# A change to a kernel

A Trainium2 kernel in raw Bass. Each change is traced through the code before it is run; then its result is given, and at the end why.

## The inputs

From the reference program:

~~~python
D_MODEL = 2048
BATCH = 1
SEQ = 256
DEPTH = 2
N_EVEN = (DEPTH + 1) // 2
N_ODD = DEPTH // 2
Q_BLOCK = 128
EPS = 1e-6
NEG_INF = -1e30
NSA_HEADS = 8
NSA_KV_HEADS = 2
NSA_GROUP = NSA_HEADS // NSA_KV_HEADS
NSA_HEAD_DIM = 128
CMP_LEN = 32
CMP_STRIDE = 16
CMP_HIDDEN = 256
SLC_LEN = 64
SLC_TOPN = 16
WINDOW = 512
MLA_HEADS = 8
MLA_Q_RANK = 512
MLA_KV_RANK = 512
MLA_NOPE = 128
MLA_ROPE = 64
MLA_V = 128
ROPE_THETA = 10000.0
FOX_HEADS = 16
FOX_HEAD_DIM = D_MODEL // FOX_HEADS
REL_BUCKETS = 32
REL_MAX_DIST = 4096
FFN_HIDDEN = ((8 * D_MODEL + 2) // 3 + 255) // 256 * 256
EVEN_SPLITS = (NSA_HEADS * NSA_HEAD_DIM, 3 * 2 * NSA_KV_HEADS * NSA_HEAD_DIM, 3 * NSA_HEADS,
               MLA_Q_RANK, MLA_KV_RANK, MLA_ROPE)
EVEN_IN = sum(EVEN_SPLITS)
EVEN_MIX = NSA_HEADS * NSA_HEAD_DIM + MLA_HEADS * MLA_V
FOX_SPLITS = (D_MODEL, D_MODEL, D_MODEL, FOX_HEADS, D_MODEL)
FOX_IN = sum(FOX_SPLITS)
kernel_name = 'hybrid_nsa_mla_fox_trunk'
~~~

The reference program's inputs, by name, type and shape:

~~~text
x: float32 [1, 256, 2048]
c: float32 [1, 2048]
positions: int32 [1, 256]
rel_bias: float32 [32, 8]
ada_w: float32 [2, 2048, 12288]
ada_b: float32 [2, 12288]
norm_mix: float32 [2, 2048]
norm_ffn: float32 [2, 2048]
ffn_w1: float32 [2, 2048, 5632]
ffn_w3: float32 [2, 2048, 5632]
ffn_w2: float32 [2, 5632, 2048]
even_w_in: float32 [1, 2048, 3672]
even_w_out: float32 [1, 2048, 2048]
nsa_gate_b: float32 [1, 24]
nsa_cmp_pos_k: float32 [1, 32, 128]
nsa_cmp_w1_k: float32 [1, 4096, 256]
nsa_cmp_w2_k: float32 [1, 256, 128]
nsa_cmp_pos_v: float32 [1, 32, 128]
nsa_cmp_w1_v: float32 [1, 4096, 256]
nsa_cmp_w2_v: float32 [1, 256, 128]
mla_q_norm: float32 [1, 512]
mla_w_uq: float32 [1, 512, 1536]
mla_kv_norm: float32 [1, 512]
mla_w_ukv: float32 [1, 512, 2048]
fox_w_in: float32 [1, 2048, 8208]
fox_w_out: float32 [1, 2048, 2048]
fox_f_b: float32 [1, 16]
fox_q_norm: float32 [1, 128]
fox_k_norm: float32 [1, 128]
final_norm: float32 [2048]
~~~

## The kernel

This version passes the check below. Parts that the changes do not touch are left out, as marked.

~~~python
from contextlib import ExitStack
import numpy as np
import concourse.bass as bass
import concourse.mybir as mybir
F32, F32R, BF16, I32 = mybir.dt.float32, mybir.dt.float32r, mybir.dt.bfloat16, mybir.dt.int32
ALU, ACT, AX = mybir.AluOpType, mybir.ActivationFunctionType, mybir.AxisListType
P, T, D, FF = 128, 256, 2048, 5632
KT = D // P
EPS, NEG = 1e-6, -1e30
RING = 4
SH1, SC1, G1, SH2, SC2, G2 = range(6)
# ... lines 12 to 18 stand in the diff
ADA_APART = (1, SH1)
ADA_BEFORE = dict(zip([v for v in ADA_DONE if v != ADA_APART][1:], [v for v in ADA_DONE if v != ADA_APART]))
BUCKET_FROM = [1, 2, 3, 4, 5, 6, 7, 8, 9, 10, 11, 12, 13, 14, 15, 16, 23, 32, 46, 64, 91, 128, 182, 256,
               363, 512, 725, 1024, 1449, 2048, 2897]
C_ID, C_UT, C_ONE, C_NEG, C_THR, C_INV, C_CM, C_CN = 0, 128, 256, 384, 512, 513, 545, 575
C_ALL = 605
V_C, V_MIX, V_FFN, V_QN, V_KVN, V_FQ, V_FK, V_PK = 0, 16, 48, 80, 84, 88, 89, 90
V_PV, V_ADA = 122, 154
def constants():
    c = np.zeros((P, C_ALL), np.float32)
    i = np.arange(P)
    c[:, C_ID:C_ID + P] = np.eye(P)
    c[:, C_UT:C_UT + P] = i[:, None] <= i[None, :]
    c[:, C_ONE:C_ONE + P] = 1.0
    c[:, C_NEG:C_NEG + P] = np.where(i[None, :] > i[:, None], NEG, 0.0)
    c[:, C_THR] = np.tile(np.array([NEG] + BUCKET_FROM, np.float32), 4)
    c[:, C_INV:C_INV + 32] = np.float32(10000.0) ** (-np.arange(32, dtype=np.float32) / np.float32(32))
    end = np.arange(N_CMP) * CMP_STRIDE + CMP_LEN - 1
    for tb in range(2):
        seen = end[None, :] <= (i + P * tb)[:, None]
        c[:, C_CM + 15 * tb:C_CM + 15 * tb + 15] = seen
        c[:, C_CN + 15 * tb:C_CN + 15 * tb + 15] = np.where(seen, 0.0, NEG)
    return c
class Unit:
    def __init__(self, kind, s, n, w_before, a_before, r_before, src=None, nk=0, cols=0, kt0=0, vec=None, kt=0):
        self.kind, self.s, self.n, self.w_before, self.a_before, self.r_before = kind, s, n, w_before, a_before, r_before
        self.src, self.nk, self.cols, self.kt0, self.vec, self.kt = src, nk, cols, kt0, vec, kt
        if kind == "a":
            self.vec, self.kt = ADA_ORDER[n]
class Chunk:
    def __init__(self, name, i, units, buf, before):
        self.name, self.i, self.units, self.buf, self.before = name, i, units, buf, before
        self.w = [u for u in units if u.kind == "w"]
# ... lines 52 to 55 left out
    def tick(self, ins, key, by=1):
# ... lines 57 to 64 left out
class Plan:
# ... lines 66 to 69 left out
    def unit(self, kind, **kw):
        u = Unit(kind, self.s, {"w": self.w, "a": self.a, "r": self.r}[kind], self.w, self.a, self.r, **kw)
        self.s += 1
        self.w += kind == "w"
        self.a += kind == "a"
        self.r += kind == "r"
        self.kinds.append(kind)
        return u
    def chunk(self, name, i, weights, ada=0, buf=None, early=()):
        units, done = [], 0
        for j, (src, nk, cols, kt0) in enumerate(weights):
            units.append(early[j] if j < len(early) else self.unit("w", src=src, nk=nk, cols=cols, kt0=kt0))
            while done < ada * (j + 1) // len(weights):
                units.append(self.unit("a"))
# ... lines 84 to 88 left out
class Up:
    def __init__(self, plan, layer, part, first, n, ada):
        self.vec = ADA_ORDER[plan.a][0] if ada else None
        assert not ada or ADA_ORDER[plan.a][1] == 0
        self.layer, self.first, self.n, self.ada = layer, first, n, ada
        self.key = ("up", layer, part)
        self.peel = int(part == 0)
        self.na = 4 if ada else 0
        self.s0, self.w0, self.a0, self.before = plan.s, plan.w, plan.a, list(plan.last)
        self.pattern = []
        for j in range(8):
            self.pattern.append(("w", j))
            if ada and j >= 4:
                self.pattern.append(("a", j - 4))
        assert len(self.pattern) % RING == 0
        assert plan.kinds[-RING:] == ["w"] * RING
        for i in range(n):
            for kind, j in self.pattern:
                u = plan.unit(kind, nk=4, cols=512)
                if i == j == 0 and kind == "w":
                    self.unit0 = u
        plan.last = [self.key + ("gate",), self.key + ("up",)]
    def at(self, kind, j):
        return self.pattern.index((kind, j))
class Machine:
    def __init__(self, nc, t, ctx, known):
# ... lines 115 to 128 left out
        self.RAW = sb("RAW", [P, RING, 2048])
        self.WHI = sb("WHI", [P, 2, 2048], F32R)
        self.WLO = sb("WLO", [P, 2, 2048], F32R)
        ((self.AHI, self.ALO), (_, self.XG), (self.O, self.BF, self.W2C, self.HCT, self.KCT, self.VCN),
         (_, self.KN, self.KRT, self.RP)) = overlay(
            [("AHI", [P, KT, T], F32R), ("ALO", [P, KT, T], F32R)],
            [("XG_ROOM", [P, KT, T], F32), ("XG", [P, KT, T], F32)],
# ... lines 136 to 138 left out
        (self.GHI, self.GLO), (self.XT, self.CQH, self.CQL), (self.QN, self.QR), (self.KT_F, self.V_F) = overlay(
            [("GHI", [P, KT, T], F32R), ("GLO", [P, KT, T], F32R)],
# ... lines 141 to 158 left out
        self.COND = sb("COND", [P, KT])
        self.GS = sb("GS", [P, 4, KT])
        self.SHM = sb("SHM", [P, 4, KT])
        self.MD = sb("MD", [P, KT])
# ... lines 163 to 192 left out
        self.PS = ctx.enter_context(nc.psum_tensor("PS", [P, 8, 512], F32))
        self.ID, self.UT, self.ONE = (self.CON[:, c:c + P] for c in (C_ID, C_UT, C_ONE))
        self.raw_full = [ctx.enter_context(nc.semaphore(f"raw_full{i}")) for i in range(RING)]
        self.make_plan(t)
    def __getitem__(self, name):
        if name not in self.signals:
            self.signals[name] = Signal(self.ctx.enter_context(self.nc.semaphore(name)),
                                        self.known.get(name) if self.known else None)
        return self.signals[name]
    def acc(self, buf):
        return self.PS[:, 2 * buf:2 * buf + 2, :]
    def tps(self, k):
        return self.PS[:, 4 + 2 * k:6 + 2 * k, :].rearrange("p a (b t) -> p (a b) t", t=T)
    def x_turned(self, g):
        return self.PS[:, 2 * (g % 2):2 * (g % 2) + 2, :].rearrange("p a (b t) -> p (a b) t", t=T)
    def scaled_rows(self, g):
        return (self.ST, self.S2)[g % 2][:].rearrange("p a (b t) -> p (a b) t", t=T)
    def rows_key(self, c, tb):
        return c.key if tb else (c.key, 0)
    def adder(self, vec):
        return self.ACC2 if vec == ADA_APART else self.ACC
    def make_plan(self, t):
        plan = self.plan = Plan()
        def rows(w, cols, n, per=4, tiles=KT):
            return [(w[k * P:(k + per) * P, cols:cols + n].rearrange("(k p) n -> p k n", p=P), per, n, k)
                    for k in range(0, tiles, per)]
        win, wout, fin, fout = (t[n][0] for n in ("even_w_in", "even_w_out", "fox_w_in", "fox_w_out"))
        self.prologue, self.opening = [], []
        for kt in range(KT):
            if kt >= KT - 2:
# ... lines 223 to 229 stand in the diff
            (tuple(win[:, a:b].rearrange("(k p) n -> p k n", p=P) for a, b in ((2560, 2584), (3608, 3672))), KT, 88, 0)]))
        self.cmp_in = [[plan.unit("r", src=src, nk=nk, cols=cols, kt0=kt0) for src, nk, cols, kt0 in rows(t[n][0], 0, 256, per=8, tiles=32)]
                       for n in ("nsa_cmp_w1_k", "nsa_cmp_w1_v")]
        self.nsa_ada = [plan.unit("a") for _ in range(8)]
        self.mla_in = ([plan.chunk("mla", i, rows(t["mla_w_uq"][0], 384 * i, 384, tiles=4), 1) for i in range(4)]
                       + [plan.chunk("mla", 4 + i, rows(t["mla_w_ukv"][0], 512 * i, 512, tiles=4), 1) for i in range(4)])
        self.mla_ada = [plan.unit("a") for _ in range(8)]
        self.even_out = [plan.chunk("out0", i, rows(wout, 512 * i, 512), (3, 3, 2, 0)[i]) for i in range(4)]
        def ffn(layer, ada_up, ada_down):
            parts = []
            for k, (first, n) in enumerate(((0, 4), (4, 4), (8, 3))):
                up = Up(plan, layer, k, first, n, ada_up[k])
                down = []
                for i in range(4):
                    ws = [(t["ffn_w2"][layer][512 * (first + c):512 * (first + c + 1), 512 * i:512 * i + 512]
                           .rearrange("(k p) n -> p k n", p=P), 4, 512, 4 * ((c + 1) % n)) for c in range(n)]
                    down.append(plan.chunk(f"down{layer}{k}", i, ws, ada_down[k][i]))
                parts.append((up, down))
            return parts
        none = (0, 0, 0, 0)
        self.ffns = [ffn(0, (True, True, True), ((3, 3, 2, 0), (3, 3, 2, 0), (2, 1, 1, 0)))]
        self.fox_kind = [("q", 0), ("f", 0), ("k", 0), ("v", 0)] + [(kind, part) for part in (1, 2, 3) for kind in "qkv"]
        self.fox_at = {kp: s for s, kp in enumerate(self.fox_kind)}
        self.fox_in = [plan.chunk("fox", s, rows(fin, 3 * D, 16, per=KT) if kind == "f" else rows(fin, D * "qkv".index(kind) + 512 * part, 512), 1)
                       for s, (kind, part) in enumerate(self.fox_kind)]
        self.fox_g = [plan.chunk("fox_g", i, rows(fin, 3 * D + 16 + 512 * i, 512), (3, 2, 3, 2)[i], buf=(i + 1) % 2) for i in range(4)]
        self.fox_out = [plan.chunk("out1", i, rows(fout, 512 * i, 512), (3, 3, 3, 0)[i], buf=(i + 1) % 2) for i in range(4)]
# ... lines 257 to 263 stand in the diff
        self.norm_of = {"out0": 1, "down02": 2, "out1": 3, "down12": "final"}
        order = [("even_in", i) for i in range(7)] + [("cmp", 0), ("cmp", 1)]
        order += [("mla", i) for i in range(6)] + [("rope", i) for i in range(3)] + [("mla", 6), ("mla", 7)] + [("even_o", g) for g in range(4)]
        for layer in range(2):
            order += [("norm", 2 * layer + 1, g) for g in range(4)]
            for k in range(3):
                order += [("up", layer, k), ("up", layer, k, "last")]
            if layer == 0:
                order += [("norm", 2, g) for g in range(4)] + [("fox", s) for s, (kind, _) in enumerate(self.fox_kind) if kind in "qk"]
                order += [("fox_g", i) for i in range(4)]
        self.before_batch = dict(zip(order[1:], order[:-1]))
    def freed_by(self, key):
        name, i = key[0], key[1]
        if name == "even_in":
            return ("st_copied", key) if i < 3 else ("nv_ready", key) if i < 5 else ("st_ready", key) if i < 7 else ("gk_kept", key)
        if name == "up":
            return ("silu_done", key) if key[-1] == "gate" else ("st_ready", key[:3] + ("last",))
        if name == "mla":
            return ("heads_kept", key)
        if name == "fox":
            return ({"q": "st_ready", "k": "st_ready", "v": "heads_kept", "f": "fz_ready"}[self.fox_kind[i][0]], key)
        if name == "fox_g":
            return ("og_ready", key)
        if name == "cmp":
# ... lines 288 to 294 stand in the diff
        if key[0] == "norm":
            return ("tf_ready", key + (None,))
        if key in (("even_in", 5), ("even_in", 6)):
            return ("tf_ready", key)
        if key[0] in ("even_o", "up", "fox_g"):
            return ("lo_split", key)
        return ("t_read", key)
    def w_view(self, tile, u):
        return tile[:, (u.s if tile is self.RAW else u.n) % (RING if tile is self.RAW else 2), 0:u.nk * u.cols]
def flat(tile):
    return tile.rearrange("p a b -> p (a b)")
def sync_program(block, nc, t, out, m):
    @block.sync
    def _(sp):
        kinds = m.plan.kinds
        def load(u):
            if u.s >= RING:
                if kinds[u.s - RING] == "r":
                    sp.wait_ge(m["row_used"].sem, u.r_before - sum(k == "r" for k in kinds[u.s - RING + 1:u.s]))
                elif kinds[u.s - RING] == "w":
                    sp.wait_ge(m["lo_ready"].sem, u.w_before - sum(k == "w" for k in kinds[u.s - RING + 1:u.s]))
                else:
                    sp.wait_ge(m["ada_used"].sem, u.a_before - sum(k == "a" for k in kinds[u.s - RING + 1:u.s]))
            slot, full = u.s % RING, m.raw_full[u.s % RING]
            if u.src is None:
                (layer, seg), kt = u.vec, u.kt
                sp.dma_start(m.RAW[:, slot, :], t["ada_w"][layer][P * kt:P * kt + P, D * seg:D * seg + D]).then_inc(full, 16)
                return
            dst = m.w_view(m.RAW, u).rearrange("p (k n) -> p k n", n=u.cols)
# ... lines 324 to 332 left out
        def load_up(up):
            w1, w3 = t["ffn_w1"][up.layer], t["ffn_w3"][up.layer]
            layer, seg = up.vec or (0, 0)
            def turn(i, first):
                for j, (kind, n) in enumerate(up.pattern):
                    held, k = up.pattern[j - RING]
                    ago = j < RING
                    if first and ago:
                        sp.wait_ge(m["lo_ready"].sem, up.w0 - (RING - 1 - j))
# ... lines 342 to 345 left out
                    slot = (up.s0 + j) % RING
                    if kind == "a":
                        at = slice(P * n, P * n + P) if first else bass.ds(i * (4 * P) + P * n, P)
                        sp.dma_start(m.RAW[:, slot, :], t["ada_w"][layer][at, D * seg:D * seg + D]).then_inc(m.raw_full[slot], 16)
                    else:
                        at = slice(512 * up.first, 512 * up.first + 512) if first else bass.ds(i * 512 + 512 * up.first, 512)
                        src = (w1 if n < 4 else w3)[512 * (n % 4):512 * (n % 4) + 512, at]
                        sp.dma_start(m.RAW[:, slot, :].rearrange("p (k n) -> p k n", n=512),
# ... lines 354 to 358 left out
        for u in m.prologue[:RING]:
# ... lines 360 to 362 left out
        for u in m.prologue[RING:]:
            load(u)
        for c in m.even_in:
            for u in c.units:
                if u not in m.opening:
# ... lines 368 to 395 left out
def gpsimd_program(block, nc, t, out, m):
    @block.gpsimd
    def _(pool):
        m["zeroed"].tick(pool.memset(m.RBS, 0.0), "shifted")
        m["zeroed"].tick(pool.memset(m.TBL, 0.0), "table")
        rows = [t["ada_b"][layer:layer + 1, D * seg:D * seg + D] for layer, seg in ((0, G1), (0, G2), (1, G1), (1, G2))]
# ... lines 402 to 407 left out
        pool.wait_ge(m["ada_sum"].sem, m["ada_sum"].at(((1, G2), 3)))
        m["gain_full"].tick(pool.dma_start(m.ACC[:], t["final_norm"].rearrange("(a n) -> a n", a=1).to_broadcast([P, D])), 0, 16)
        pool.wait_ge(m["gain_full"].sem, m["gain_full"].at(0))
def scalar_program(block, nc, t, out, m):
    @block.scalar
    def _(act):
        A = nc.scalar.activation
        def wait(name, key):
            act.wait_ge(m[name].sem, m[name].at(key))
        prepared = set()
        def hi(u):
# ... lines 419 to 421 left out
            act.wait_ge(m.raw_full[u.s % RING], 16 * (u.s // RING + 1))
            if isinstance(u.src, tuple):
                wait(f"kr_full{u.s % RING}", u.kt0)
            if u.n >= 2:
                act.wait_ge(m["w_used"].sem, u.n - 1)
            A(m.w_view(m.WHI, u), m.w_view(m.RAW, u), ACT.Copy).then_inc(m["hi_ready"].sem, 1)
# ... lines 428 to 470 left out
        def keep_x(n, i):
# ... lines 472 to 476 left out
            for j in range(4):
                kt = 4 * i + j
                src = m.PS[:, 6:8, P * j:P * j + P] if i == 3 else m.tps(i % 2)[:, j, :].rearrange("p (b t) -> p b t", b=2)
                m["xg_kept"].tick(A(m.XG[:, kt, :].rearrange("p (b t) -> p b t", b=2), src, ACT.Copy, scale=m.GS[:, n, kt:kt + 1]), ("norm", n, i))
# ... lines 481 to 487 left out
        def highs(n, g, tb=None):
# ... lines 489 to 492 left out
            for j in range(4):
                kt = 4 * g + j
                m["hi_split"].tick(A(m.AHI[:, kt, cols], m.scaled_rows(g)[:, j, cols], ACT.Identity, bias=m.SHM[:, n, kt:kt + 1]), ("norm", n, g, tb, j))
# ... lines 496 to 508 left out
        for at, src in ((V_C, t["c"].rearrange("a (k p) -> (a k) p", p=P)),
                        (V_MIX, t["norm_mix"].rearrange("a (k p) -> (a k) p", p=P)),
                        (V_FFN, t["norm_ffn"].rearrange("a (k p) -> (a k) p", p=P)),
                        (V_QN, t["mla_q_norm"].rearrange("a (k p) -> (a k) p", p=P)),
                        (V_KVN, t["mla_kv_norm"].rearrange("a (k p) -> (a k) p", p=P)),
                        (V_FQ, t["fox_q_norm"]), (V_FK, t["fox_k_norm"]), (V_PK, t["nsa_cmp_pos_k"][0])):
# ... lines 515 to 519 left out
        m["silu_done"].tick(A(m.COND[:], m.VC[:, V_C:V_C + KT], ACT.Silu), "cond")
# ... lines 521 to 537 left out
        for u in m.opening:
            hi(u)
        wait("gs_ready", 0)
        for kt in range(KT):
            m["hi_split"].tick(A(m.AHI[:, kt, :], m.XG[:, kt, :], ACT.Identity, scale=m.GS[:, 0, kt:kt + 1], bias=m.SHM[:, 0, kt:kt + 1]), ("norm", 0, kt))
# ... lines 543 to 560 left out
        for i in range(2):
            act.wait_ge(m["row_used"].sem, m.cmp_in[i][-1].n + 1)
# ... lines 563 to 614 left out
        def ffn(parts, key, then, come, norm_in):
            for k, (up, down) in enumerate(parts):
# ... lines 617 to 620 left out
                def hi_at(i, j):
                    s = up.at("w", j) if j < 8 else per
                    act.wait_ge(m.raw_full[(up.s0 + s) % RING], i * (16 * per // RING) + 16 * ((up.s0 + s) // RING + 1))
                    act.wait_ge(m["w_used"].sem, i * 8 + (up.w0 + j - 1))
                    A(m.WHI[:, (up.w0 + j) % 2, :], m.RAW[:, (up.s0 + s) % RING, :], ACT.Copy).then_inc(m["hi_ready"].sem, 1)
# ... lines 626 to 671 left out
        def fox_first(c):
# ... lines 673 to 680 left out
            kind, part = m.fox_kind[c.i]
            if kind == "f":
# ... lines 683 to 686 left out
            elif kind == "v":
# ... lines 688 to 719 left out
def tensor_program(block, nc, t, out, m):
    @block.tensor
    def _(pe):
        mm, turn = nc.tensor.matmul, nc.tensor.transpose
        def wait(name, key):
            pe.wait_ge(m[name].sem, m[name].at(key))
        def product(u_n, nk, cols, stat, dst, first, last, rows=(0, 1)):
            whi, wlo = (w[:, u_n % 2, 0:nk * cols].rearrange("p (k n) -> p k n", n=cols) for w in (m.WHI, m.WLO))
            for k in range(nk):
                for tb in rows:
                    xh, xl = stat(k, tb)
                    mm(dst(tb), xh, whi[:, k, :], start=first and k == 0, stop=False)
                    mm(dst(tb), xh, wlo[:, k, :], start=False, stop=False)
                    ins = mm(dst(tb), xl, whi[:, k, :], start=False, stop=last and k == nk - 1)
# ... lines 734 to 739 left out
        def turned_product(u, stat, dst, first, last):
            whi, wlo = (w[:, u.n % 2, 0:u.nk * u.cols].rearrange("p (k n) -> p k n", n=u.cols) for w in (m.WHI, m.WLO))
            for k in range(u.nk):
                xh, xl = stat(k, None)
                mm(dst, whi[:, k, :], xh, start=first and k == 0, stop=False)
                mm(dst, wlo[:, k, :], xh, start=False, stop=False)
                ins = mm(dst, whi[:, k, :], xl, start=False, stop=last and k == u.nk - 1)
            return ins
        def unit(c, j, stat, ready, rows=(0, 1)):
            u = c.w[j]
            if j == 0 and c.before:
                wait(*m.freed_by(c.before))
            if ready:
                wait(*ready)
            pe.wait_ge(m["lo_ready"].sem, u.n + 1)
            if c.key in (("even_in", 7), ("fox", m.fox_at["f", 0])):
                turned_product(u, stat, m.acc(c.buf)[0:u.cols, 0, 0:T], j == 0, j == len(c.w) - 1).then_inc(m["w_used"].sem, 1)
                return
            ins = product(u.n, u.nk, u.cols, stat, lambda tb: m.acc(c.buf)[0:P if len(rows) == 2 else 30, tb, 0:u.cols],
                          j == 0, j == len(c.w) - 1, rows)
            ins.then_inc(m["w_used"].sem, 1)
        def finish(v):
            pe.wait_ge(m["ada_used"].sem, ADA_DONE[v])
            acc = m.adder(v)
            if v[1] in (G1, G2):
                if v == (1, G1):
                    wait("t_read", ("fox", m.fox_at["k", 3]))
                for q in range(4):
                    if q >= 2:
                        wait("row_read", (v, q - 2))
                    m["ada_sum"].tick(mm(m.PS[:, 6 + q % 2, :], m.ONE, acc[:, 512 * q:512 * q + 512], start=True, stop=True), (v, q))
            else:
                bank = m.sum_bank(v)
                for j in range(KT):
                    ins = mm(m.PS[:, bank, j:j + 1], acc[:, P * j:P * j + P], m.ONE[:, 0:1], start=True, stop=True)
                m["ada_sum"].tick(ins, (v, 3))
        def batch(key, blocks, k=0, st=True):
            if st:
                wait(m.staged_by(key), key)
            earlier = m.before_batch.get(key)
# ... lines 780 to 811 left out
        def spread(n, tb):
# ... lines 813 to 815 left out
            m["spread_done"].tick(mm(m.PS[:, 4 + tb, 0:P], m.ONE, m.DG[:, tb, :], start=True, stop=True), (n, tb))
# ... lines 817 to 835 left out
        def first_unit(n, u_n, dst):
            whi, wlo = (w[:, u_n % 2, :].rearrange("p (k n) -> p k n", n=512) for w in (m.WHI, m.WLO))
            for tb in range(2):
                for k in range(4):
                    wait("lo_split", ("norm", n, 0, tb, k))
                    xh, xl = (a[:, k, P * tb:P * tb + P] for a in (m.AHI, m.ALO))
                    mm(dst(tb), xh, whi[:, k, :], start=k == 0, stop=False)
                    mm(dst(tb), xh, wlo[:, k, :], start=False, stop=False)
                    ins = mm(dst(tb), xl, whi[:, k, :], start=False, stop=False)
# ... lines 845 to 847 left out
        def opening_unit(c, j):
# ... lines 849 to 851 left out
            for k in range(4):
                kt = u.kt0 + k
                wait("lo_split", ("norm", 0, kt))
                for tb in range(2):
                    xh, xl = (a[:, kt, P * tb:P * tb + P] for a in (m.AHI, m.ALO))
                    dst = m.acc(c.buf)[:, tb, :]
                    mm(dst, xh, whi[:, k, :], start=kt == 0, stop=False)
                    mm(dst, xh, wlo[:, k, :], start=False, stop=False)
                    ins = mm(dst, xl, whi[:, k, :], start=False, stop=kt == KT - 1)
            ins.then_inc(m["w_used"].sem, 1)
        def run(chunks, stat, ready, after=lambda c: None, rows=(0, 1), between=lambda c, j: None):
            for i, c in enumerate(chunks):
                if c.key in m.finish_at:
                    if c.i == 3:
                        wait("xg_kept", ("norm", m.norm_of[c.key[0]], 1))
                    finish(m.finish_at[c.key])
                out = c.key[0] in m.norm_of
                for j, u in enumerate(c.w):
# ... lines 870 to 881 left out
                    unit(c, j, stat(c, u), ready(c, j), rows)
                    if out and c.i and j == 0:
                        x_turn(m.norm_of[c.key[0]], c.i - 1)
                    if j == min(1, len(c.w) - 1) and i:
                        after(chunks[i - 1])
                    between(c, j)
            after(chunks[-1])
        wait("con_full", 0)
        wait("vec_full", "all")
        for (at, n), rows in zip(((0, V_PV), (V_PV, 32), (V_ADA, 96), (V_ADA + 96, 96)), m.VROWS):
            ins = turn(m.PS[:, 4, at:at + n], rows[0:n, :], m.CON[0:n, C_ID:C_ID + n])
        m["vec_turned"].tick(ins, 0)
        def bias_piece(q):
            wait("oh_ready", q)
            if q:
                wait("bias_kept", q - 1)
            for i in range(16):
                for a in range(3):
                    ins = mm(m.PS[:, 7, 32 * i:32 * i + 32], m.OH[q % 2][:, i, :], m.TBL[:, a].rearrange("p g h -> p (g h)"),
                             start=a == 0, stop=a == 2)
            m["bias_sum"].tick(ins, q)
        def x_raw(g):
            if g == 0:
                wait("x_full", "all")
            if g >= 2:
                wait("xg_ready", g - 2)
            for j in range(4):
                for tb in range(2):
                    at = 512 * g + P * j
                    ins = turn(m.x_turned(g)[:, j, P * tb:P * tb + P], m.X[:, tb, at:at + P], m.ID)
            m["t_done"].tick(ins, ("norm", 0, g))
        def spread_both():
# ... lines 914 to 930 stand in the diff
        run(m.even_in, lambda c, u: halves(m.AHI, m.ALO, u.kt0), lambda c, j: None, even_after)
        finish((0, G1))
        wait("gk_kept", ("even_in", 7))
        for tb in range(2):
            ins = turn(m.PS[:, 4, P * tb:P * tb + 88], m.GK[:, P * tb:P * tb + P], m.CON[0:88, C_ID:C_ID + 88])
        m["gk_turned"].tick(ins, 0)
        for i, units in enumerate(m.cmp_in):
            wait("cmp_b", i)
            wait(*m.freed_by(("even_in", 6 + i)))
            for u in units:
                pe.wait_ge(m.raw_full[u.s % RING], 16 * (u.s // RING + 1))
                for k in range(u.nk):
                    ins = mm(m.PS[0:30, 2 * i, 0:256], m.BF[:, i, u.kt0 + k, :], m.RAW[:, u.s % RING, 256 * k:256 * k + 256],
                             start=u.kt0 + k == 0, stop=u.kt0 + k == 31)
                m["row_used"].tick(ins, u.n)
        for i in range(2):
            batch(("cmp", i), [(m.tps(0)[:, j, 0:30], m.ST[0:30, 0, P * j:P * j + P], 30) for j in range(2)])
            wait("t_read", ("cmp", i))
            wait("w2c_full", "all")
            if i == 0:
                for k in range(2):
                    ins = mm(m.PS[:, 6, 0:30], m.W2C[:, 0, k, :], m.HCT[:, k, :], start=k == 0, stop=k == 1)
            else:
                wait("kct_ready", 0)
                for g in range(2):
                    for k in range(2):
                        ins = mm(m.PS[0:15, 6, P * g:P * g + P], m.HCT[:, k, 15 * g:15 * g + 15], m.W2C[:, 1, k, :], start=k == 0, stop=k == 1)
            m["cmp_out"].tick(ins, i)
        wait("vcn_ready", 0)
        for tb in range(2):
            for h in range(8):
                at = 15 * (8 * tb + h)
                ins = mm(m.PS[:, 0, at:at + 15], m.XT[:, h, P * tb:P * tb + P], m.KCT[:, 15 * (h // 4):15 * (h // 4) + 15], start=True, stop=True)
# ... lines 964 to 971 left out
        for tb, pt in enumerate((flat(m.TF[:]), flat(m.ST[:]))):
            for h in range(8):
                blk = 2 * h + tb
                ins = mm(m.PS[:, 4 + blk // 4, P * (blk % 4):P * (blk % 4) + P], pt[0:15, P * h:P * h + P], m.VCN[0:15, h // 4, :], start=True, stop=True)
        m["cmp_pv"].tick(ins, 0)
        wait("cmp_o", 0)
        def scores(p):
# ... lines 979 to 981 left out
            for j in range(2):
                h = h0 + j
                bank = m.PS[:, 2 * (p % 2) + j, :]
                for tb in range(2):
# ... lines 986 to 991 left out
                    ins = mm(bank[:, at:at + n], q, k, start=True, stop=not extra)
                    if extra:
                        ins = mm(bank[:, at:at + n], *extra, start=False, stop=True)
# ... lines 995 to 1003 left out
        def values(p):
# ... lines 1005 to 1008 left out
            for j in range(2):
# ... lines 1010 to 1016 left out
                mm(m.PS[:, 6, 256 * j:256 * j + P], pt[:, 0:P], v[0], start=True, stop=True)
                o = m.PS[:, 6, 256 * j + P:256 * j + 256]
                mm(o, pt[:, P:2 * P], v[0], start=True, stop=False)
                ins = mm(o, pt[:, 2 * P:3 * P], v[1], start=False, stop=True)
# ... lines 1021 to 1045 left out
        attend(8, 12, lambda p: finish((0, SC2)) if p == 8 else None)
# ... lines 1047 to 1051 left out
        def ffn(parts, n_norm):
            for k, (up, down) in enumerate(parts):
                st, td = m["st_ready"], m["t_done"]
                s0, st0, lo0 = m["silu_done"].at(up.key + ("base",)), st.at(up.key) - up.peel, m["lo_split"].at(up.key) - up.peel
                if up.key in m.finish_at:
                    finish(m.finish_at[up.key])
# ... lines 1058 to 1093 left out
                n_next = m.norm_of.get(down[0].key[0])
                for c in down:
                    if c.key in m.finish_at:
                        if c.i == 3:
                            wait("xg_kept", ("norm", n_next, 1))
                        finish(m.finish_at[c.key])
                    for j, u in enumerate(c.w):
# ... lines 1101 to 1108 left out
                        unit(c, j, halves(m.GHI, m.GLO, u.kt0), None)
# ... lines 1110 to 1114 left out
        def fox_scores(p):
# ... lines 1116 to 1118 left out
            for j in range(2):
                h = m.pairs[p][1] + j
                bank = m.PS[:, 4 + j, :]
                for tb in range(2):
                    qs, n, at = slice(P * tb, P * tb + P), P + P * tb, P * tb
                    mm(bank[:, at:at + n], m.QT_F[:, h, qs], m.KT_F[:, h, 0:n], start=True, stop=False)
                    mm(bank[:, at:at + n], m.CON[0:16, C_ID + h:C_ID + h + 1].to_broadcast([16, P]), m.CUMT[:, 0:n], start=False, stop=False)
                    ins = mm(bank[:, at + n - P:at + n], m.IDB[:], m.NEGB[:], start=False, stop=True)
            m["qk_done"].tick(ins, p)
        def fox_values(p):
            wait("pt_ready", p)
            wait("heads_kept", ("fox", m.fox_at["v", (p - 12) // 2]))
            for j in range(2):
# ... lines 1132 to 1134 left out
                mm(m.PS[:, 4, 256 * j:256 * j + P], pt[:, 0:P], v[0], start=True, stop=True)
                o = m.PS[:, 4, 256 * j + P:256 * j + 256]
                mm(o, pt[:, P:2 * P], v[0], start=True, stop=False)
                ins = mm(o, pt[:, 2 * P:3 * P], v[1], start=False, stop=True)
# ... lines 1139 to 1144 left out
        def cumulate():
            wait("ls_kept", 0)
            mm(m.PS[:, 4, 0:16], m.UT, m.Z[:, 3, 0, :], start=True, stop=True)
            mm(m.PS[:, 4, 16:32], m.ONE, m.Z[:, 3, 0, :], start=True, stop=False)
            m["cum_done"].tick(mm(m.PS[:, 4, 16:32], m.UT, m.Z[:, 3, 1, :], start=False, stop=True), 0)
# ... lines 1150 to 1154 left out
        def fox_after(c):
            if c.key[0] == "fox_g" or c.key[0] == "fox" and m.fox_kind[c.i][0] in "qk":
                if c.key == ("fox_g", 0):
                    wait("row_read", ((1, G1), 3))
# ... lines 1159 to 1180 left out
def vector_program(block, nc, t, out, m):
    @block.vector
    def _(dve):
        V = nc.vector
        TS, TT, STT = V.tensor_scalar, V.tensor_tensor, V.scalar_tensor_tensor
        def wait(name, key):
            dve.wait_ge(m[name].sem, m[name].at(key))
# ... lines 1188 to 1192 left out
        def lo(u):
# ... lines 1194 to 1199 left out
            TT(m.w_view(m.WLO, u), m.w_view(m.RAW, u), m.w_view(m.WHI, u).bitcast(F32), ALU.subtract).then_inc(m["lo_ready"].sem, 1)
        def ada(u):
            v, kt, acc = u.vec, u.kt, m.adder(u.vec)
            dve.wait_ge(m.raw_full[u.s % RING], 16 * (u.s // RING + 1))
            raw = m.RAW[:, u.s % RING, :]
            if kt == 0:
                if v in ADA_BEFORE:
                    wait("ada_sum", (ADA_BEFORE[v], 3))
                TS(acc[:], raw, m.COND[:, 0:1], None, ALU.mult).then_inc(m["ada_used"].sem, 1)
            else:
                dve.wait_ge(m["ada_used"].sem, u.n)
                STT(out=acc[:], in0=raw, scalar=m.COND[:, kt:kt + 1], in1=acc[:], op0=ALU.mult, op1=ALU.add).then_inc(m["ada_used"].sem, 1)
        def finish(v):
            layer, seg = v
            n = 2 * layer + (seg >= SH2)
            if seg in (G1, G2):
                wait("grow_bias", 2 * layer + (seg == G2))
                for q in range(4):
                    wait("ada_sum", (v, q))
                    row = m.GROW[:, 512 * q:512 * q + 512]
                    m["row_read"].tick(TT(row, m.PS[:, 6 + q % 2, :], row, ALU.add), (v, q))
                dve.wait_ge(m["row_read"].sem, m["row_read"].value)
                return
            wait("ada_sum", (v, 3))
            modulate(layer, seg, n, m.PS[:, m.sum_bank(v), 0:KT])
        def modulate(layer, seg, n, total):
            bias = m.VC[:, V_ADA + 96 * layer + KT * seg:V_ADA + 96 * layer + KT * seg + KT]
            if seg in (SH1, SH2):
                m["sum_read"].tick(TT(m.SHM[:, n, :], total, bias, ALU.add), (layer, seg))
                dve.wait_ge(m["sum_read"].sem, m["sum_read"].value)
                m["sh_ready"].tick(V.tensor_copy(m.MARK, m.SHM[:, n, 0:1]), n)
                dve.wait_ge(m["sh_ready"].sem, m["sh_ready"].value)
            else:
                gain = m.VC[:, (V_MIX if seg == SC1 else V_FFN) + KT * layer:][:, 0:KT]
                m["sum_read"].tick(TT(m.MD[:], total, bias, ALU.add), (layer, seg))
                dve.wait_ge(m["sum_read"].sem, m["sum_read"].value)
                m["gs_ready"].tick(STT(out=m.GS[:, n, :], in0=m.MD[:], scalar=1.0, in1=gain, op0=ALU.add, op1=ALU.mult), n)
                dve.wait_ge(m["gs_ready"].sem, m["gs_ready"].value)
        def chunk_done(c):
            dve.wait_ge(m["w_used"].sem, c.w[-1].n + 1)
        def run(chunks, first=lambda c: None, second=lambda c: None, then=(), between=lambda c, j: None, last=None):
            for i, c in enumerate(chunks):
                seen = 0
                for u in c.units:
                    if u.kind == "a":
                        ada(u)
# ... lines 1246 to 1253 left out
                    if seen == 1 and c.key in m.finish_at:
                        finish(m.finish_at[c.key])
# ... lines 1256 to 1301 left out
        link(TS(m.ANG[:, 2:4, :], m.ANG[:, 2:4, :], 12582912.0, None, ALU.subtract))
        for part in (6.28125, 0.0019350051879882812, 3.0199159819567e-07):
            link(STT(out=m.ANG[:, 0:2, :], in0=m.ANG[:, 2:4, :], scalar=-part, in1=m.ANG[:, 0:2, :], op0=ALU.mult, op1=ALU.add))
        link(TS(m.ANG[:, 0:2, :], m.ANG[:, 0:2, :], float(np.float32(3.1415925)), float(np.float32(-3.1415925)), ALU.min, ALU.max))
        link(STT(out=m.ANG[:, 2:4, :], in0=m.ANG[:, 0:2, :], scalar=-1.0, in1=m.ANG[:, 0:2, :], op0=ALU.mult, op1=ALU.min))
        m["ang_ready"].tick(TS(m.ANG[:, 2:4, :], m.ANG[:, 2:4, :], np.pi / 2, None, ALU.add), 0)
        for a, (src, rest) in enumerate(((m.DL, m.DL2), (m.DL2, m.DL3), (m.DL3, None))):
            for g in range(4):
                ins = V.tensor_copy(m.TBL[32 * g:32 * g + 32, a, g, :], src[32 * g:32 * g + 32, :])
            link(ins)
            if rest is not None:
                for g in range(4):
                    s = slice(32 * g, 32 * g + 32)
                    ins = TT(rest[s, :], src[s, :], m.TBL[s, a, g, :], ALU.subtract)
                link(ins)
        def steps(q):
            tb, i0 = (0, 16 * q) if q < 2 else (1, 16 * (q - 2))
            if q >= 2:
                wait("bias_sum", q - 2)
            for i in range(16):
                ins = TS(m.OH[q % 2][:, i, :], m.POST[:, P * tb:P * tb + P], m.PSG[:, i0 + i:i0 + i + 1], m.CON[:, C_THR:C_THR + 1],
                         ALU.subtract, ALU.is_ge)
            m["oh_ready"].tick(ins, q)
        def keep_bias(q):
            tb, s0 = (0, 64 * q) if q < 2 else (1, 64 * (q - 2))
            wait("bias_sum", q)
            dst = m.BIAS[:, :, P * tb + s0:P * tb + s0 + 64].rearrange("p h s -> p s h")
            m["bias_kept"].tick(V.tensor_copy(dst, m.PS[:, 7, :].rearrange("p (s h) -> p s h", h=8)), q)
        inverse_root(("norm", 0), 2, D)
# ... lines 1331 to 1356 stand in the diff
                wait("lo_split", ("norm", 0, kt - 4))
            m["tf_ready"].tick(TS(m.TF[:, kt % 4, :], m.XG[:, kt, :], m.GS[:, 0, kt:kt + 1], m.SHM[:, 0, kt:kt + 1], ALU.mult, ALU.add), ("norm", 0, kt))
        modulated(0)
        for kt in range(KT):
            if kt + 1 < KT:
                modulated(kt + 1)
            wait("tf_ready", ("norm", 0, kt))
            split_lo(("norm", 0, kt), m.ALO[:, kt, :], m.TF[:, kt % 4, :], m.AHI[:, kt, :])
        def even_first(c):
            if c.i == 7:
                chunk_done(c)
                dve.wait_ge(m["lo_split"].sem, m["lo_split"].value)
                m["gk_kept"].tick(V.tensor_copy(m.GK, m.acc(c.buf)[0:88, 0, 0:T]), c.key)
            elif c.i >= 5:
                inverse_root(c.key, 2, 512)
                wait("t_done", m.before_batch[c.key])
                for tb in range(2):
                    m["st_ready"].tick(TS(m.ST[:, tb, :], m.acc(c.buf)[:, tb, :], m.RS[:, 3, tb:tb + 1], None, ALU.mult), c.key)
        def even_second(c):
            if c.i == 7:
                return
            wait("t_done", c.key)
            if c.i < 3:
                m["t_read"].tick(V.tensor_copy(m.XT[:, 4 * c.i:4 * c.i + 4, :], m.tps(0)), c.key)
            elif c.i < 5:
                at = 12 + 2 * (c.i - 3)
                m["t_read"].tick(V.tensor_copy(m.XT[:, at:at + 2, :], m.tps(0)[:, 0:2, :]), c.key)
            else:
                at, gain = 4 * (c.i - 5), (V_QN, V_KVN)[c.i - 5]
# ... lines 1386 to 1390 left out
        finish((0, G1))
# ... lines 1392 to 1494 left out
        def nsa_between(p):
            ada(m.nsa_ada[p])
# ... lines 1497 to 1529 left out
        def mla_between(p):
            if p == 8:
                finish((0, SC2))
            ada(m.mla_ada[2 * (p - 8)])
        attend(8, 12, mla_between, lambda p: ada(m.mla_ada[2 * (p - 8) + 1]))
# ... lines 1535 to 1584 left out
        def lows(n, g, tb=None):
            cols = slice(0, T) if tb is None else slice(P * tb, P * tb + P)
            for j in range(4):
                kt = 4 * g + j
                wait("hi_split", ("norm", n, g, tb, j))
                key = ("norm", n, g, None) if tb is None else ("norm", n, g, tb, j)
                m["lo_split"].tick(STT(out=m.ALO[:, kt, cols], in0=m.scaled_rows(g)[:, j, cols], scalar=m.SHM[:, n, kt:kt + 1],
                                       in1=m.AHI[:, kt, cols].bitcast(F32), op0=ALU.add, op1=ALU.subtract), key)
# ... lines 1593 to 1612 left out
        def ffn(parts, then, come, norm_in):
            for k, (up, down) in enumerate(parts):
                following = (parts[k + 1][0].unit0,) if k < 2 else then
                s0, t0, h0 = m["silu_done"].at(up.key + ("base",)), m["t_done"].at(up.key) - up.peel, m["hi_split"].at(up.key) - up.peel
                if up.key in m.finish_at:
                    finish(m.finish_at[up.key])
                def clear():
                    if up.ada:
                        wait("ada_sum", (ADA_BEFORE[up.vec], 3))
                        link(V.memset(m.ACC[:], 0.0))
                per = len(up.pattern)
                def lo_at(i, s, j):
                    dve.wait_ge(m["hi_ready"].sem, i * 8 + (up.w0 + j + 1))
                    dve.wait_ge(m["w_used"].sem, i * 8 + (up.w0 + j - 1))
                    TT(m.WLO[:, (up.w0 + j) % 2, :], m.RAW[:, (up.s0 + s) % RING, :], m.WHI[:, (up.w0 + j) % 2, :].bitcast(F32), ALU.subtract).then_inc(m["lo_ready"].sem, 1)
                def hidden(i, first):
                    for s, (kind, j) in list(enumerate(up.pattern))[1:] + [(per, ("w", 8))]:
                        slot, full = (up.s0 + s) % RING, 16 * ((up.s0 + s) // RING + 1)
                        if kind == "a":
                            if first and j == 0:
                                clear()
                            dve.wait_ge(m.raw_full[slot], i * (16 * per // RING) + full)
                            dve.wait_ge(m["ada_used"].sem, i * 4 + (up.a0 + j))
                            col = slice(j, j + 1) if first else bass.ds(i * 4 + j, 1)
                            STT(out=m.ACC[:], in0=m.RAW[:, slot, :], scalar=m.COND[:, col], in1=m.ACC[:],
# ... lines 1638 to 1675 left out
                for c in down:
                    seen = 0
                    for u in c.units:
                        if u.kind == "a":
                            ada(u)
# ... lines 1681 to 1685 left out
                        if seen == 1 and c.key in m.finish_at:
                            finish(m.finish_at[c.key])
# ... lines 1688 to 1693 left out
                        if seen == len(c.w) and c.i and m.norm_of.get(c.key[0]) == "final":
# ... lines 1695 to 1705 left out
        def fox_first(c):
# ... lines 1707 to 1716 left out
            kind, part = m.fox_kind[c.i]
            if kind in "qk":
# ... lines 1719 to 1724 left out
            elif kind == "f":
# ... lines 1726 to 1730 left out
        def fox_second(c):
            if c.key[0] == "fox_g":
                split_lo(c.key, m.GLO[:, 4 * c.i:4 * c.i + 4, :], m.tps(1), m.GHI[:, 4 * c.i:4 * c.i + 4, :])
            elif c.key[0] == "fox" and m.fox_kind[c.i][0] in "qk":
                kind, part = m.fox_kind[c.i]
                wait("t_done", c.key)
                dst, gain = (m.QT_F, V_FQ) if kind == "q" else (m.KT_F, V_FK)
# ... lines 1738 to 1783 left out
def declare(nc, arrays):
    t = {n: nc.dram_tensor("in_" + n, a.shape, mybir.dt.from_np(a.dtype), kind="ExternalInput").ap() for n, a in arrays.items()}
    return t, nc.dram_tensor("out", (1, T, D), F32, kind="ExternalOutput").ap()
# ... lines 1787 to 1797 left out
~~~

## The check

Each version is built for the chip and then run in the instruction-level simulator with its race detector on. The run must end, and the outputs must be finite and agree with the reference within bounds. A version can fail by a data race, a semaphore race, a deadlock, NaN or inf, wrong values, a read of memory that it has not written, or a refusal by the build. The simulator fills memory that was never written with NaN and refuses most reads of bytes that still belong to an earlier tile. The race detector takes semaphore waits and drains, with what follows from them, as order. Queue order serves between TensorE's matmuls and transposes, except in the row-tile case below; on another engine it does not order a compute instruction's write after an earlier compute instruction's read, whatever the distance. It also counts as data races, when nothing orders them, two engines on one PSUM bank and 32-partition quadrant, reads included; two matmuls from different row tiles of one tiling mode into one bank and quadrant; and two Pool instructions in which different Q7 cores both read or both write the same 16 partitions, the cores being counted from each operand's start partition. A wait on an engine's compute instruction covers its earlier compute instructions. Most reads of SBUF or PSUM bytes last written under another tensor's name are refused, padding included.

## Change 1, to the kernel above

~~~diff
--- before.py
+++ after.py
@@ -12,7 +12,7 @@
 N_CMP, CMP_LEN, CMP_STRIDE = 15, 32, 16
 NSA_SCALE, MLA_SCALE, FOX_SCALE = 128 ** -0.5, 192 ** -0.5, 128 ** -0.5
 ADA_ORDER = [((layer, seg), kt) for layer, seg, a, b in (
-    (0, G1, 0, 16), (0, SC2, 0, 16), (0, SH2, 0, 16), (0, G2, 0, 16),
+    (0, SH1, 0, 16), (0, G1, 0, 16), (0, SC2, 0, 16), (0, SH2, 0, 16), (0, G2, 0, 16),
     (1, SH1, 0, 8), (1, SC1, 0, 16), (1, SH1, 8, 16), (1, SC2, 0, 16), (1, G1, 0, 16), (1, SH2, 0, 16), (1, G2, 0, 16))
     for kt in range(a, b)]
 ADA_DONE = {vec: n + 1 for n, (vec, kt) in enumerate(ADA_ORDER) if kt == KT - 1}
@@ -223,7 +223,7 @@
                 src, nk, cols, kt0 = rows(win, 0, 512)[kt - (KT - 2)]
                 self.opening.append(plan.unit("w", src=src, nk=nk, cols=cols, kt0=kt0))
                 self.prologue.append(self.opening[-1])
-            self.prologue += [plan.unit("r", vec=(0, seg), kt=kt) for seg in (SC1, SH1)]
+            self.prologue += [plan.unit("a"), plan.unit("r", vec=(0, SC1), kt=kt)]
         self.even_in = [plan.chunk("even_in", i, rows(win, 512 * i + (24 if i > 4 else 0), 512), (2, 2, 2, 3, 3, 2, 2)[i],
                                    early=self.opening if i == 0 else ()) for i in range(7)]
         self.even_in.append(plan.chunk("even_in", 7, [
@@ -257,7 +257,7 @@
         during = {("fox", 4): 0, ("fox", 5): 1, ("fox", 7): 2, ("fox", 8): 3, ("fox", 10): 4, ("fox", 11): 5, ("fox_g", 0): 6, ("fox_g", 1): 7}
         self.pair_in = {key: 12 + p for key, p in during.items()}
         self.ffns.append(ffn(1, (True, False, False), (none, none, none)))
-        assert plan.a == len(ADA_ORDER) and plan.r == 2 * KT + 8
+        assert plan.a == len(ADA_ORDER) and plan.r == KT + 8
         self.pairs = [(n, h) for n in ("sel", "win", "mla") for h in (0, 2, 4, 6)] + [("fox", h) for h in range(0, 16, 2)]
         self.finish_at = {("down00", 0): (0, G2), ("down01", 0): (1, SC1), ("down02", 0): (1, SH1), ("fox_g", 1): (1, G1), ("down10", 0): (1, G2),
                           ("out0", 3): (0, SH2), ("down02", 3): (1, SC2), ("out1", 3): (1, SH2)}
@@ -288,7 +288,7 @@
             return ("st_copied", key)
         return ("y_read", key)
     def sum_bank(self, v):
-        return 7 if v == (0, SC2) else 6
+        return {(0, SH1): 4, (0, SC2): 7}.get(v, 6)
     def staged_by(self, key):
         return "st_copied" if key[0] in ("cmp", "mla") or key in [("even_in", i) for i in range(5)] else "st_ready"
     def t_freed_by(self, key):
@@ -914,17 +914,17 @@
             wait("diag_ready", 0)
             m["spread_done"].tick(mm(m.PS[:, 5, 0:T], m.ONE, m.DGF, start=True, stop=True), 0)
         wait("silu_done", "cond")
-        side = {8: lambda: (x_raw(0), x_raw(1)), 10: spread_both, 14: lambda: (x_raw(2), x_raw(3))}
-        side.update({16 + 2 * q: lambda q=q: bias_piece(q) for q in range(6)})
+        side = {4: lambda: (x_raw(0), x_raw(1), spread_both()), 6: lambda: (x_raw(2), x_raw(3))}
+        side.update({7 + q: lambda q=q: bias_piece(q) for q in range(6)})
         for k, u in enumerate([u for u in m.prologue if u.kind == "r"]):
             pe.wait_ge(m.raw_full[u.s % RING], 16 * (u.s // RING + 1))
             for j in range(KT):
-                at = KT * (u.vec[1] == SH1) + j
-                ins = mm(m.PS[:, 6, at:at + 1], m.RAW[:, u.s % RING, P * j:P * j + P], m.COND[:, u.kt:u.kt + 1],
-                         start=k == j == 0, stop=k == 2 * KT - 1 and j == KT - 1)
+                ins = mm(m.PS[:, 6, j:j + 1], m.RAW[:, u.s % RING, P * j:P * j + P], m.COND[:, u.kt:u.kt + 1],
+                         start=k == j == 0, stop=k == KT - 1 and j == KT - 1)
             m["row_used"].tick(ins, ("ada", k))
             if k in side:
                 side[k]()
+        finish((0, SH1))
         def even_after(c):
             if c.i < 7:
                 staged(c.key, (0, P) if c.i in (3, 4) else range(0, 512, P))
@@ -1331,26 +1331,37 @@
         for tb in range(2):
             ins = TS(m.DG[:, tb, :], m.ID, m.RS[:, 3, tb:tb + 1], None, ALU.mult)
         m["diag_ready"].tick(ins, 0)
+        shifts = [u for u in m.prologue if u.kind == "a"]
+        for u in shifts[:3]:
+            ada(u)
         steps(0)
-        steps(1)
+        ada(shifts[3])
         wait("spread_done", 0)
         link(V.tensor_copy(m.RSP, m.PS[:, 5, 0:T]))
         for g in range(4):
             wait("t_done", ("norm", 0, g))
             m["xg_ready"].tick(TT(m.XG[:, 4 * g:4 * g + 4, :], m.x_turned(g), m.RSP.unsqueeze(1).to_broadcast([P, 4, T]), ALU.mult), g)
+            if g == 1:
+                ada(shifts[4])
+        ada(shifts[5])
+        steps(1)
         for q in range(6):
+            ada(shifts[6 + q])
             keep_bias(q)
             if q < 4:
                 steps(q + 2)
+        for u in shifts[12:14]:
+            ada(u)
         dve.wait_ge(m["bias_kept"].sem, m["bias_kept"].value)
         after = m.CON[:, C_NEG:C_NEG + P].unsqueeze(1).to_broadcast([P, 8, P])
         for at in (0, T):
             ins = TT(m.BIAS[:, :, at:at + P], m.BIAS[:, :, at:at + P], after, ALU.add)
         link(ins)
-        for u in m.opening:
+        for u, v in zip(m.opening, shifts[14:]):
             lo(u)
-        wait("row_used", ("ada", 2 * KT - 1))
-        modulate(0, SH1, 0, m.PS[:, 6, KT:2 * KT])
+            ada(v)
+        wait("row_used", ("ada", KT - 1))
+        finish((0, SH1))
         modulate(0, SC1, 0, m.PS[:, 6, 0:KT])
         def modulated(kt):
             if kt >= 4:
~~~

### Trace

1. The diff, hunk by hunk.
- `ADA_ORDER` gains (0, SH1), kt 0 to 15, at its head. `ADA_DONE` and `ADA_BEFORE` follow from it.
- The prologue replaces each `r` pair by one `a` unit and one `r` unit. This touches RAW slots, `raw_full`, `ada_used` and `row_used`.
- The assert becomes `plan.r == KT + 8`.
- `sum_bank` gives (0, SH1) bank 4.
- PE: side work moves to k = 4, 6 and 7 to 12; the row sums fill bank 6 columns 0 to 15; `finish((0, SH1))` is added.
- DVE: sixteen `ada` calls on ACC are spread through the opening; `steps(1)` moves; SH1 is taken from bank 4.

2. Counts. `Unit` of kind "a" takes `self.vec, self.kt = ADA_ORDER[n]`, so the n-th prologue `a` is ((0, SH1), n) for n = 0 to 15. The later `a` units start at n = 16 with G1 kt 0. The even_in chunks hold 2+2+2+3+3+2+2 = 16 of them, which is all of G1, as `finish((0, G1))` needs. Every later group is shifted by exactly 16, so `ADA_ORDER[plan.a][1] == 0` in `Up` holds where it held, and `plan.a == len(ADA_ORDER)` gains 16 on both sides. `r` is 16 + 8. The prologue has 34 units both before and after, so later RAW slots keep their places. This closes.

3. Does the new `vec` key reach the wrong branch? `load` takes the `u.src is None` branch for both kinds and reads `ada_w[0]` rows 128·kt and columns 2048·seg. Its waits go by `kinds[u.s - RING]`. For a2 (s = 4), kinds[0] is "a", a_before is 2 and kinds[1:4] holds one "a", so the wait is `ada_used` ≥ 1. For r2 (s = 5), kinds[1] is "r", r_before is 2 less one, so `row_used` ≥ 1. Both are right.

4. Can the three-way schedule lock up? SP loads in order a0 r0 a1 r1 and so on. a_n needs a_{n-2} used and r_n needs r_{n-2} used.
- First trips: DVE runs ada 0, 1, 2, `steps(0)`, ada 3, then waits for `spread_done`. PE reaches k = 4 when a4 and r4 are loaded, which needs ada 2 and r2. It then does x_raw(0), x_raw(1) and the spread; `diag_ready` was ticked before any ada.
- DVE then makes XG 0 and 1 and runs ada 4. r5 sits behind a5 (needs ada 3), and r6 behind a6 (needs ada 4). After k = 6, x_raw(2) and x_raw(3) wait for `xg_ready` 0 and 1, both done. DVE makes XG 2 and 3 and runs ada 5.
- k = 7 needs a7, hence ada 5. `bias_piece(0)` needs `oh_ready` 0, done. DVE then runs `steps(1)`, ada 6, `keep_bias(0)`, `steps(2)`.
- Middle, k = 9: a9 needs ada 7, which DVE runs in trip q = 1 before `keep_bias(1)`. `bias_piece(2)` needs `oh_ready` 2 from trip q = 0 and `bias_kept` 1.
- k = 12: a12 needs ada 10 from trip q = 4. `keep_bias(5)` follows ada 11, whose load needs only ada 9.
No cycle so far.

5. The end of the prologue: w0 is s = 28, a14 29, r14 30, w1 31, a15 32, r15 33. w0 needs a12 (s = 24), run by `shifts[12:14]`. a14 needs r12, r14 needs a13, w1 needs r13, a15 needs w0's `lo_ready`, r15 needs a14. DVE runs lo(w0), ada 14, lo(w1), ada 15, an order that matches. ACT's `hi` for u.n of 0 and 1 does not wait on `w_used`. Then DVE waits for `row_used` ("ada", 15), which PE ticks before its own wait `ada_used` ≥ 16 in `finish`. DVE has already issued ada 15. There is no deadlock on the printed lines.

6. ACC. ada 0 writes ACC whole by `TS`, as kt is 0 and (0, SH1), the first entry, is not in `ADA_BEFORE`. Each later one waits for `ada_used` ≥ u.n. G1's kt 0 waits for `ada_sum` ((0, SH1), 3), which PE ticks after reading ACC. So no overwrite races with the PE read. The values are right: ACC[p, n] sums COND[p, kt]·W[128kt+p, n], and the matmul with ONE's column sums over p.

7. Bank 4. Its earlier writer is the vector transpose, before `vec_turned`. PE's finish comes after `wait("silu_done", "cond")`, and COND is computed from VC, which was copied out of that bank. DVE reads bank 4 only after `ada_sum`. PE's next writes to bank 4 are the even_in transposes; `opening_unit` first waits for `lo_split` ("norm", 0, kt), a DVE tick after the `sum_read` one, so it covers the read. The sixteen `start=True` matmuls clear written bits over the bank, but by the Trainium skill's PSUM page data stays, and nothing accumulates across them. This closes.

8. Banks 5, 6 and 7. Bank 6 has one `start` at k = j = 0; each other column finds its bit clear at first and overwrites, then accumulates. DVE reads it after `row_used` ("ada", 15). Bank 7 is guarded both ways by `bias_sum` and `bias_kept`. Bank 5 is read after `spread_done` and written again only behind `lo_split`. Banks 0 to 3 keep the `xg_ready` guard. No two engines meet.

9. `steps(1)` now runs after XG but writes OH[1] for the first time, and `steps(3)` still waits for `bias_sum` 1. The order of SH1 before SC1 is kept, so ACT's wait for `gs_ready` 0 still covers SHM.

10. COND. `ada` 0 reads `m.COND` with a wait only on `raw_full`. Formerly the first ada came after DVE's wait for `row_used`, and PE had waited for `silu_done` "cond", so order followed. Now ada 0 runs without that wait. Is there another? `inverse_root(("norm", 0), 2, D)` comes just before. If it waits for the tick of an ACT compute instruction issued after the Silu, that wait covers the Silu, since a wait on an engine's compute instruction covers its earlier compute instructions. The lines of `inverse_root` and ACT's lines after the Silu are left out. The printed lines neither prove the order nor break it.

11. ACC is now written while OH, TBL, DG and RSP are live. Whether ACC shares bytes with one of them is in left-out allocation lines; `ACC` does not appear in the printed overlays. Operands are legal: fp32 SBUF for DVE, fp32 matmul into PSUM, all starting at partition 0.

12. Weighing. Counts, slots, schedule and banks all close. The riskiest new access is DVE's early read of COND, a possible data race if no omitted wait covers it; behind it stands a hidden overlay of ACC. The line likeliest to cover COND is the `inverse_root(("norm", 0), 2, D)` call, whose wait is not printed. For the new bank 4 traffic the closing line is `wait("lo_split", ("norm", 0, kt))`. The forecast is a pass, with a data race as the main alternative.

Verdict before the run: it passes the check (chance of passing: 70 in 100).

### Result

The version passed the check. It also gave the right result on a Trainium2 chip.

## Why change 1 passed

A near version deadlocked:

~~~text
DeadlockException: Deadlock detected!
simulate(): machine quiescent with 52 timeline(s) still parked — deadlock:
  core 0 I-116: parked on SemWait { wait: SyncWait { sync_type: semaphore, id: 108, ant_name: Some("lo_ready"), wait_mode: sem_ge_imm, wait_value: Some(1), wait_reg: None }, receive_overhead_ns: 0 }
  core 0 I-13145: parked on SemWait { wait: SyncWait { sync_type: semaphore, id: 100, ant_name: Some("raw_full0"), wait_mode: sem_ge_imm, wait_value: Some(144), wait_reg: None }, receive_overhead_ns: 11 }
[cut]
~~~

From that version to this one:

~~~diff
--- before.py
+++ after.py
@@ -1351,5 +1351,5 @@
             if q < 4:
                 steps(q + 2)
-        for u in shifts[12:]:
+        for u in shifts[12:14]:
             ada(u)
         dve.wait_ge(m["bias_kept"].sem, m["bias_kept"].value)
@@ -1358,6 +1358,7 @@
             ins = TT(m.BIAS[:, :, at:at + P], m.BIAS[:, :, at:at + P], after, ALU.add)
         link(ins)
-        for u in m.opening:
+        for u, v in zip(m.opening, shifts[14:]):
             lo(u)
+            ada(v)
         wait("row_used", ("ada", KT - 1))
         finish((0, SH1))
~~~

The place most easily broken is the tail of the prologue, where `a` and `w` units share RAW slots. The order is w0 (s = 28), a14 (29), r14 (30), w1 (31), a15 (32), r15 (33). With `RING = 4`, a15 reuses w0's slot 0. `load` therefore waits for `lo_ready` at `u.w_before` 2 less one `w` (w1) in between, which is 1. DVE gives that tick in `lo(w0)`.

This version runs `shifts[12:14]`, then the pairs `lo(u)` and `ada(v)`, so `lo(w0)` comes before `ada` of a15.

The near version ran `for u in shifts[12:]:`, so `ada` of a15 stood ahead of every `lo`. That `ada` waits for `raw_full0` ≥ 16·(32 // 4 + 1) = 144. The message shows both ends: I-116 on `lo_ready` ≥ 1, likely SP's load of a15, and I-13145 on `raw_full0` ≥ 144, likely DVE's `ada`. SP needs DVE's `lo`, and DVE's `lo` stands behind the wait for SP's load.

The rule comes from the code: a unit that reuses a slot is loaded only after the slot's last reader has ticked, so DVE must consume units in a compatible order.

The trace in hindsight. Step 5 decided it: it names w0, a14, w1 and a15 with their right s, finds that a15 needs w0's `lo_ready`, and matches DVE's order to that. The near version breaks exactly there. Step 10 rested on left-out lines (`inverse_root`, and ACT's lines after the Silu). Step 11 rested on the unseen allocation of ACC. Step 7 in part took the copy of VC and the even_in transposes from lines not printed. The pass under the race detector settles the doubts of steps 10 and 11 for the simulator, and the chip run gave the right result, though one right result does not prove that COND is ordered.

To carry over. When units of several kinds share one ring of load slots, compute for each late unit which earlier unit held its slot, and check that the consuming engine issues that unit's releasing instruction before it waits for the new load.
